# A change to a kernel

A Trainium2 kernel in Tile. Each change is traced through the code before it is run; then its result is given, and at the end why.

## The inputs

From the reference program:

~~~python
D_MODEL = 1024
BATCH = 1
SEQ = 1024
DEPTH = 1
GRID_W = 64
CTX_LEN = 256
LRU_WIDTH = 1280
LRU_BLOCKS = 16
LRU_BLOCK = LRU_WIDTH // LRU_BLOCKS
LRU_CONV = 4
LRU_C = 8.0
RWKV_HEAD = 64
RWKV_WIDTH = 1024
RWKV_HEADS = RWKV_WIDTH // RWKV_HEAD
LORA_W = 64
LORA_A = 64
LORA_G = 160
RWKV_IN = 3 * RWKV_WIDTH + 2 * LORA_W + 2 * LORA_A + LORA_G
N_IN = 2 * LRU_WIDTH + RWKV_IN + 2 * D_MODEL
D_FF = ((8 * D_MODEL // 3 + 255) // 256) * 256
RMS_EPS = 1e-6
GN_EPS = 64e-5
L2_EPS = 1e-12
kernel_name = 'hybrid_rglru_rwkv7_prefix_block'
~~~

The reference program's inputs, by name, type and shape:

~~~text
x: float32 [1, 1024, 1024]
c: float32 [1, 1024]
ctx: float32 [1, 256, 1024]
c_ctx: float32 [1024]
norm_mix_g: float32 [1, 1024]
norm_ffn_g: float32 [1, 1024]
w_mod: float32 [1, 1024, 6144]
b_mod: float32 [1, 6144]
w_in: float32 [1, 1024, 8096]
lru_conv_w: float32 [1, 2, 4, 1280]
lru_conv_b: float32 [1, 2, 1280]
lru_wa: float32 [1, 2, 16, 80, 80]
lru_ba: float32 [1, 2, 1280]
lru_wx: float32 [1, 2, 16, 80, 80]
lru_bx: float32 [1, 2, 1280]
lru_lambda: float32 [1, 2, 1280]
w_o_lru: float32 [1, 1280, 1024]
rwkv_mu: float32 [1, 2, 3488]
rwkv_w0: float32 [1, 2, 1024]
rwkv_w2: float32 [1, 2, 64, 1024]
rwkv_a0: float32 [1, 2, 1024]
rwkv_a2: float32 [1, 2, 64, 1024]
rwkv_g2: float32 [1, 160, 1024]
rwkv_k_k: float32 [1, 1024]
rwkv_k_a: float32 [1, 1024]
rwkv_r_k: float32 [1, 16, 64]
rwkv_ln_g: float32 [1, 1024]
rwkv_ln_b: float32 [1, 1024]
w_o_rwkv: float32 [1, 1024, 1024]
w_out: float32 [1, 1024, 1024]
w_ffn_in: float32 [1, 1024, 5632]
w_ffn_out: float32 [1, 2816, 1024]
norm_final_g: float32 [1024]
~~~

## The kernel

This version passes the check below. Parts that the changes do not touch are left out, as marked.

~~~python
import math
from contextlib import ExitStack
import concourse.bass as bass
import concourse.tile as tile
from concourse import mybir
from concourse._compat import with_exitstack
F32 = mybir.dt.float32
F32R = mybir.dt.float32r
AF = mybir.ActivationFunctionType
ALU = mybir.AluOpType
AX = mybir.AxisListType
PSUM = bass.MemoryType.PSUM
DRAM = bass.MemoryType.DRAM
P = 128
D = 1024
KD = D // P
SEQ = 1024
CTX = 256
T = SEQ + CTX
# ... lines 20 to 24 left out
NH = 16
NU = 2 * NH
NSTEP = T // 32
# ... lines 28 to 31 left out
NEGC0 = -C0
RMS_EPS = 1e-6
GN_EPS = 64e-5
L2_EPS = 1e-12
# ... lines 36 to 41 stand in the diff
    act_last = None
    def act(self, *a, **b):
        ins = self.nc.scalar.activation(*a, **b).ins
        if self.act_last is not None:
            self.tc.add_manual_dep(ins, self.act_last, NOSYNC, reason="table order")
        self.act_last = ins.name
def bcast(ap, axis, n):
    a = ap.unsqueeze(axis)
    shape = list(a.shape)
    shape[axis] = n
    return a.to_broadcast(shape)
def split(nc, hi, lo, src, eng=None):
    nc.scalar.copy(hi, src)
    (eng or nc.vector).tensor_tensor(lo, src, hi.bitcast(F32), ALU.subtract)
def split2(nc, hi, lo, src, eng=None):
    nc.vector.tensor_copy(hi, src)
    (eng or nc.vector).tensor_tensor(lo, src, hi.bitcast(F32), ALU.subtract)
def load_split(k, src, n, tag, eng=None):
    nc = k.nc
    raw = k.wpool.tile([P, n], F32, name="wraw_" + tag, tag="wraw", bufs=k.wbufs[0])
    k.wlast = nc.sync.dma_start(raw, src).ins.name
# ... lines 63 to 70 left out
def rstd_all(k, pool, psum, src, n, tag, bufs=2):
    nc = k.nc
    sq = pool.tile([P, KD, n], F32, name="sq_" + tag, tag="sq", bufs=bufs)
    nc.scalar.activation(sq, src, AF.Square)
    for m in (4, 2, 1):
        nc.gpsimd.tensor_tensor(sq[:, 0:m], sq[:, 0:m], sq[:, m:2 * m], ALU.add)
    ss = psum.tile([P, 512], F32, name="ss_" + tag, tag="ss", bufs=k.ssbufs)
    nc.tensor.matmul(ss[:, 0:n], k.ones, sq[:, 0], start=True, stop=True)
    rt = pool.tile([P, n], F32, name="rt_" + tag, tag="rt", bufs=2)
    nc.scalar.activation(rt, ss[:, 0:n], AF.Sqrt, bias=k.eps_rms, scale=1.0 / D)
    rs = pool.tile([P, n], F32, name="rs_" + tag, tag="rstd", bufs=5)
    nc.vector.reciprocal(rs, rt)
    return rs
def modulated(k, pool, src, rs, n, gs, sh, hi, lo, tag, aside=()):
    nc = k.nc
    for kk in range(KD):
        t = pool(kk) if callable(pool) else pool.tile([P, n], F32, name=f"mt_{tag}_{kk}", tag="mt", bufs=4)
        if kk in aside:
            nc.scalar.activation(t, src[:, kk], AF.Identity, scale=gs[:, kk:kk + 1])
# ... lines 90 to 94 left out
def in_order(k, dma):
    if k.dma_last is not None:
        k.tc.add_manual_dep(dma.ins, k.dma_last, NOSYNC, reason="order")
# ... lines 98 to 102 left out
    ps = psum.tile([P, 2, 2], F32, name=f"psmod{t}", tag="psmod", bufs=2)
# ... lines 104 to 133 left out
    k.ident = small(k, "ident", [P, P])
# ... lines 135 to 147 left out
def phase0_h(k):
    nc, A = k.nc, k.A
    with k.tc.tile_pool(name="p0", bufs=1) as pool, k.tc.tile_pool(name="ps0", bufs=1, space=PSUM) as ps:
        csb = silu_rows(k, pool, 2)
        xs, rs = {}, {}
# ... lines 153 to 163 left out
        sh = k.cpool.tile([P, 2, KD], F32, name="sh_mix")
# ... lines 165 to 170 left out
def inproj(k, m, ps, segs, mt=P, src=None):
    nc = k.nc
    src = k.A["w_in"][m] if src is None else src
# ... lines 174 to 192 left out
def phase_ux(k):
    nc = k.nc
    k.inbufs = 3
    with k.tc.tile_pool(name="pux", bufs=1) as pool, k.tc.tile_pool(name="psux", bufs=2, space=PSUM) as ps, \
            k.tc.tile_pool(name="pl1", bufs=1) as k.lpool1, k.tc.tile_pool(name="plru", bufs=4) as lp:
# ... lines 198 to 201 left out
        done = 0
        for m in range(10):
            outs = inproj(k, UX0 + m, k.psin, SEGS)
            u = pool.tile([P, T], F32, name=f"ux{m}", tag="ux")
# ... lines 206 to 213 left out
        fill = plain(k)
# ... lines 215 to 223 left out
                    zv = pool.tile([P, T], F32, name=f"zv{j}", tag="ux")
                    shift(k, zv, outs, V0 + j - R0)
                v_rows(k, pool, ps, zv, j)
        for _ in bg:
# ... lines 228 to 230 left out
NFILL = 15
# ... lines 232 to 236 left out
    for m, dst, i in jobs[start:]:
# ... lines 238 to 242 left out
def prio_next(k, g, off):
    with k.tc.high_priority(offset=off):
        next(g, None)
# ... lines 246 to 257 left out
    nc.scalar.activation(e, ab, AF.Exp, scale=-1.0)
# ... lines 259 to 279 left out
UQ = CTX + 3 + SEQ + 1
LGB = (4, 4, 3, 4)
LHB = 3
LDUP = 32
def lru_blocks(k, pool, ps):
# ... lines 285 to 290 left out
    def load(n):
        up = ups[n % NUP]
        for dst, src in ((slice(0, LB), slice(n * LB, (n + 1) * LB)), (slice(LB, P), slice(n * LB + LDUP, (n + 1) * LB))):
            nc.sync.dma_start(up[dst, 3:3 + CTX], k.ux_d[src, SEQ:T])
            nc.sync.dma_start(up[dst, 6 + CTX:6 + CTX + SEQ], k.ux_d[src, 0:SEQ])
        gw = pool.tile([P, 2, 2, 2, LB], F32R, name=f"gw{n}", tag="gw", bufs=2)
        for i in range(2):
            raw = pool.tile([P, 4 * LB], F32, name=f"gwr{n}_{i}", tag="gwr", bufs=1)
            nc.sync.dma_start(raw, k.A["lru_w"][n][:, i * 4 * LB:(i + 1) * 4 * LB])
            gf = gw[:, i].rearrange("p g d c -> p (g d c)")
            nc.scalar.copy(gf, raw)
            nc.gpsimd.tensor_scalar(raw, raw, k.lsel[:, 1:2], None, ALU.mult)
            nc.vector.scalar_tensor_tensor(gf, gf.bitcast(F32), k.lsel[:, 0:1], raw, ALU.mult, ALU.add)
        return up, gw
    def conv(n):
        up, gw = load(n)
        out = []
        for d in range(2):
            xc = pool.tile([P, UQ], F32, name=f"lxc{n}_{d}", tag="lxc", bufs=LGB[3])
# ... lines 310 to 347 left out
    nxt = conv(0)
    yield
    for n in range(LBLK):
        cur_, nxt = nxt, None
        if CEARLY and n + 1 < LBLK:
            nxt = conv(n + 1)
# ... lines 354 to 357 left out
        cur = []
        for d in range(2):
            xc = cur_[d][0]
# ... lines 361 to 364 left out
            for o in (0, 512):
                hl = parts(n, d, xc, o, 512)
# ... lines 367 to 373 left out
            hl = parts(n, d, xc, 1024, w)
# ... lines 375 to 383 left out
        for d in range(2):
            xc, r, gi, a = cur[d]
# ... lines 386 to 393 left out
        prev = cur
        if not CEARLY and n + 1 < LBLK:
            nxt = conv(n + 1)
# ... lines 397 to 409 left out
def shift(k, z, outs, m, base=0):
# ... lines 411 to 426 left out
    for n, mu, sh in (("cmu", k.mu, [P, 27]), ("cmu2", k.mu2, [LORA_G2, 1])):
# ... lines 428 to 442 left out
def kk_norm(k, pool, ps, zk, u, parts):
# ... lines 444 to 456 left out
    for o, n, j in parts:
        rx = k.prep.tile([P, 4, 2, 64], F32, name=f"krx{u}_{o}", tag="ksq", bufs=2)
        nc.scalar.copy(rx[:, 0:n // P], bcast(rr[:, o // P:o // P + n // P], 3, 64))
        pb = ps.tile([P, 512], F32, name=f"kpb{u}_{o}", tag="aux")
# ... lines 461 to 464 left out
def v_rows(k, pool, ps, zv, j):
    nc = k.nc
    for o, n in SEGS:
        nt = n // P
        vt = pool.tile([P, 4, P], F32, name=f"vt{j}_{o}", tag="vt")
        pv = ps.tile([P, 4, P], F32, name=f"pv{j}_{o}", tag="aux", bufs=1)
        for t in range(nt):
            nc.tensor.transpose(pv[:, t], zv[:, o + t * P:o + (t + 1) * P], k.ident)
        nc.scalar.copy(vt[:, 0:nt], pv[:, 0:nt])
        nc.sync.dma_start(k.v_d.rearrange("(t p) c -> p t c", p=P)[:, o // P:o // P + nt, j * P:(j + 1) * P], vt[:, 0:nt])
def step_of(d, c):
    lat = SEQ // 32
    c = c + 8 if c < lat else c - lat
    return c if d == 0 else (7 - c if c < 8 else 47 - c)
def steps(ap, d, c, n, by=1, base=0):
    a = step_of(d, c) - base
    return ap[a::(by if d == 0 else -by)][0:n]
def wkv_operands(k, pool, ps, u, zr, zk, kk, ws, bc):
# ... lines 483 to 486 left out
    def gates(i):
        j, o = place(i)
        sl = slice(o, o + n)
        wh, wl = ws(j)
        Gs, as_ = [], []
        for d in range(2):
            G = k.gpad[d][k.gturn % 2]
            lo_, hi_ = (0, 64) if d == 0 else (1, 65)
            pz = ps.tile([P, 2, n], F32, name=f"pz{j}_{o}_{d}", tag="pz", bufs=1)
            for g in range(2):
                for w in (wh, wl):
                    nc.tensor.matmul(pz[:, g], w[:, g, d], k.lora[g][d][:, sl], start=(w is wh), stop=(w is wl))
            k.act(G[:, :, lo_:hi_], pz[:, 0].rearrange("p (a b) -> p a b", b=64), AF.Sigmoid, bias=k.w0[:, d, j:j + 1])
            a = pool.tile([P, n], F32, name=f"av{j}_{o}_{d}", tag="av", bufs=4)
            k.act(a, pz[:, 1], AF.Sigmoid, bias=k.a0[:, d, j:j + 1])
            f = G.rearrange("p a b -> p (a b)")
# ... lines 503 to 506 left out
            Gs.append(G)
            as_.append(a)
        k.gturn += 1
        return Gs, as_
    def operands(i, Gs, as_):
        j, o = place(i)
# ... lines 513 to 535 stand in the diff
            (nc.gpsimd if 2 in POOLOPS else nc.vector).tensor_tensor(o16(kb, 0), c16(kd), c16(ep), ALU.mult)
            nc.vector.scalar_tensor_tensor(a, kk[:, sl], -1.0, a, ALU.mult, ALU.mult)
            (nc.gpsimd if 1 in POOLOPS else nc.vector).tensor_tensor(o16(kb, 1), c16(a), c16(ep), ALU.mult)
            for h in range(2):
                r = slice(64 * h, 64 * h + 64)
                s3 = lambda t: t.rearrange("p (e c s) -> p e c s", c=2, s=32)[r]
                e3 = lambda w: em[:, :, w].rearrange("p e (c s) -> p e c s", s=32)[r]
                nc.gpsimd.tensor_tensor(kr[r, :, :, h, 1], s3(kk[:, sl]), e3(inc), ALU.mult)
                if lat:
# ... lines 545 to 551 stand in the diff
            pt = ps.tile([P, 4, P], F32, name=f"pkt{j}_{o}_{d}", tag="aux")
            for e in range(4):
# ... lines 554 to 571 stand in the diff
            nc.gpsimd.tensor_tensor(kds[0], kds[0], zr[:, sl], ALU.mult)
            pbn = ps.tile([P, 2, 2], F32, name=f"pbn{j}_{o}", tag="aux")
            for t in range(2):
                nc.tensor.matmul(pbn[:, t], kds[0][:, t * P:(t + 1) * P], k.rkblk[:, j], start=True, stop=True)
            nc.vector.tensor_copy(k.bonus[:, o // P:o // P + 2, j], pbn)
    for grp in ((0, 1), (2, 3)):
        ready = [(i,) + gates(i) for i in grp]
        for r in ready:
            operands(*r)
            yield
def wkv_inverse(k, pool, u, bc):
    nc = k.nc
    ctx = u < 2
    bpt = pool.tile([P, 32, 32], F32, name=f"bp{u}", tag="bp", bufs=1)
    nc.vector.transpose(bpt[0:64], bc[0:64])
    nc.vector.transpose(bpt[64:P, :, ::-1], bc[64:P, ::-1, :])
# ... lines 588 to 590 left out
    yield
    for t in range(31):
# ... lines 593 to 597 left out
        if t % 8 == 7:
            yield
    xo = pool.tile([P, 32, 32], F32, name=f"xo{u}", tag="bp", bufs=1)
# ... lines 601 to 603 left out
    for g in range(4):
        d, c = g // 2, g % 2
        src = xo[32 * g:32 * g + 32]
# ... lines 607 to 615 stand in the diff
    nc = k.nc
    sub = lambda out, a, b: nc.vector.tensor_tensor(out, a, b.bitcast(F32), ALU.subtract)
    z, z2 = [pool.tile([mt, SEQ], F32, name=f"gd{mt}", tag="zr", bufs=2) for mt in (P, LORA_G2)]
    shift(k, z, inproj(k, GD0, pin, LAT), GD0 - R0)
    k.act(z, z, AF.Sigmoid)
    zh, zl = [pool.tile([P, SEQ], F32R, name="gz" + n, tag="km", bufs=2) for n in "hl"]
# ... lines 622 to 624 left out
    zs = pool.tile([P, SEQ], F32R, name="gzs", tag="bc", bufs=1)
    q = [slice(32 * i, 32 * i + 32) for i in range(4)]
# ... lines 627 to 634 left out
    for i in range(2):
        c = slice(i * 512, i * 512 + 512)
        gh, gl, gx = pool.tile([P, 512], F32R, name=f"g2h{i}", tag="kb", bufs=KBB), gl2[:, i], gx2[:, i]
# ... lines 638 to 645 left out
    for t in range(8):
        s = slice(t * P, (t + 1) * P)
        for c, (gh, gl, gx) in enumerate(gs):
            pg = (ps.tile([P, 512], F32, name=f"pgate{t}_{c}", tag="aux") if GAUX else pin.tile([P, 512], F32, name=f"pgate{t}_{c}", tag="in", bufs=k.inbufs))
# ... lines 650 to 656 stand in the diff
    nc = k.nc
    k.lora = []
    for g, m in enumerate((WD0, AD0)):
        outs = inproj(k, m, pin, SEGS)
        x = [cp.tile([P, T], F32R, name=f"lora{g}_{d}") for d in range(2)]
        for o, n, t in ((0, SEQ, "zr"), (SEQ, CTX, "av")):
# ... lines 663 to 666 left out
            c = slice(o, o + n)
            for d in range(2):
                a, b = [slice(64 * i, 64 * i + 64) for i in (d, 1 - d)]
# ... lines 670 to 672 left out
def phase_a2(k, hc):
    nc, A, tc = k.nc, k.A, k.tc
    k.inbufs = 3
    NUNIT = 2 + KD
    with tc.tile_pool(name="pprep", bufs=1) as k.prep, tc.tile_pool(name="pa2c", bufs=1) as cp, \
            tc.tile_pool(name="pa2", bufs=2) as pool, tc.tile_pool(name="psa2", bufs=2, space=PSUM) as ps, \
            ExitStack() as right:
# ... lines 680 to 690 stand in the diff
        k.gpad, k.gturn = [], 0
        for d in range(2):
            g = [cp.tile([P, 4, 65], F32, name=f"gpad{d}_{i}") for i in range(2)]
            for t in g:
                nc.gpsimd.memset(t[:, :, (64 if d == 0 else 0):][:, :, 0:1], 0.0)
            k.gpad.append(g)
        k.msk = cp.tile([P, 2, 64], F32, name="msk")
        nc.sync.dma_start(k.msk, A["wkv_mask"])
# ... lines 699 to 704 stand in the diff
                    invs.pop(0)
        def weights(j):
# ... lines 707 to 713 stand in the diff
            return ws[j]
        def prepare(u):
            zk = pool.tile([P, SEQ], F32, name=f"zk{u}", tag="zk", bufs=2)
# ... lines 717 to 726 left out
        fill = plain(k, NFILL)
        nd = FILLA
        for _ in range(FILLA):
            next(fill)
# ... lines 731 to 733 left out
                    return (b + (d - b) * (x - a) / (c - a)) * (26 - NFILL)
            return 26 - NFILL
        nxt = prepare(0)
# ... lines 737 to 742 stand in the diff
                    if u == 0:
# ... lines 744 to 759 stand in the diff
NEND = 1
SETV = 0
SETDVE = 0
XDVE = 40
XACT = 0
PACE = 1
MORE = (1, 2, 3)
NRD = 3
XPACE = 1
GNI = 1
# ... lines 770 to 794 stand in the diff
    return ap[i0:i1 + 1:i1 - i0] if i1 > i0 else ap[i0::i1 - i0][0:2]
# ... lines 796 to 896 stand in the diff
    nc, A = k.nc, k.A
    for q in range(2):
        sl = slice(q * 512, q * 512 + 512)
        hs = []
        for i in range(10):
            r = slice(i * P, (i + 1) * P)
# ... lines 903 to 912 left out
        for o in range(KD):
# ... lines 914 to 917 left out
            for c in (slice(0, 5 * P), slice(5 * P, 10 * P)):
# ... lines 919 to 923 left out
            for i in range(10):
                c = slice(i * P, (i + 1) * P)
                hi, lo = hs[i]
                for x, (w, h) in enumerate(((whi, hi), (whi, lo), (wlo, hi))):
                    ins = nc.tensor.matmul(p, w[:, c], h, start=(i + x == 0), stop=(i == 9 and x == 2)).ins
                    if k.pe_after is not None:
                        k.tc.add_manual_dep(ins, k.pe_after, NOSYNC, reason="pace")
                        k.pe_after = None
                    yield 1
            nc.vector.tensor_tensor(g, p, g, ALU.mult)
            nc.sync.dma_start(k.t1_d[o * P:(o + 1) * P, sl], g)
FILL0 = 0
LASTN = 2
CTXP = 8
CTXO = 1500
SETO = 1000
TAIL = 45
FILLAT = (3, 7)
COPYD = (1, 3)
CTXW = 1
POOLOPS = (0,)
# ... lines 945 to 989 stand in the diff
            k.pe_after = k.pe_last
            if next(fill, 0) == 0:
                break
        k.pe_after = None
def adaln_rest(k):
    nc, A = k.nc, k.A
    csb = k.gnp.tile([P, D], F32, name="csb1", tag="rows", bufs=2)
    nc.sync.dma_start(csb, bcast(A["c_rows"][0], 0, P))
    nc.scalar.activation(csb, csb, AF.Silu)
    for t in range(16, 48):
        wm = k.gnp.tile([P, D], F32, name=f"wmr{t}", tag="big", bufs=GBUFS)
        ins = nc.sync.dma_start(wm, A["w_modT"][t - 8]).ins
        pace(k, ins)
        nc.vector.scalar_tensor_tensor(wm, wm, 1.0, csb, ALU.mult, ALU.mult, accum_out=k.modv[:, t, 0:1])
        nc.vector.tensor_tensor(k.modv[:, t, 0:1], k.modv[:, t, 0:1], k.bmod[:, t:t + 1], ALU.add)
        yield
HALVES = ((2, 3, 4, 5), (0, 1, 6, 7))
HSEGS = (((256, 0, 512),), ((0, 0, 256), (768, 256, 256)))
def half_load(k, half, dst, src, paced=False):
    for t, c, w in HSEGS[half]:
        ins = k.nc.sync.dma_start(dst[..., c:c + w], src[..., t:t + w]).ins
        if paced:
            pace(k, ins)
def pace(k, ins):
    k.tc.add_manual_dep(ins, k.wlast, NOSYNC, reason="pace")
def norms(k, pool, ps):
    k.lng, k.lnb = [pool.tile([P, D], F32, name="c_" + n, tag="rows", bufs=2) for n in ("lng", "lnb")]
    k.nc.sync.dma_start(k.lng, k.A["rwkv_ln_g"])
    k.nc.sync.dma_start(k.lnb, k.A["rwkv_ln_b"])
    for tb, last in ((3, 27), (4, 27), (2, 31), (5, 31), (1, 35), (6, 35)):
        while k.step < last:
            yield
        yield from group_norm(k, pool, ps, tb)
GBUFS = 7
def group_norm(k, pool, ps, tb, out=None):
    nc = k.nc
    tok = slice(tb * P, (tb + 1) * P)
    half = 0 if tb in HALVES[0] else 1
    col = HALVES[half].index(tb) * P
    big = lambda nm: pool.tile([P, NH, 64], F32, name=f"{nm}{tb}", tag="big", bufs=GBUFS)
    sm = lambda nm: pool.tile([P, NH], F32, name=f"{nm}{tb}", tag=nm, bufs=1)
    flat = lambda t: t.rearrange("p a i -> p (a i)")
    y, v, g = big("gy"), big("gv"), big("gg")
    y1 = k.c1p.tile([P, NH, 64], F32, name="gy1_7") if tb == 7 else big("gy1")
    for t, src in ((v, k.v_d), (g, k.gate_d), (y, k.y_d[0]), (y1, k.y_d[1])):
        nc.sync.dma_start(flat(t), src[tok])
    yield
    nc.gpsimd.tensor_tensor(v, v, bcast(k.bonus[:, tb].rearrange("p j h -> p (j h)"), 2, 64), ALU.mult)
# ... lines 1038 to 1043 left out
    s, s2, rt, rs = sm("gs"), sm("gs2"), sm("grt"), sm("grs")
# ... lines 1045 to 1077 left out
def proj(k, ps, name, w, nk, xs, n=512):
    nc = k.nc
    p = ps.tile([P, 512], F32, name=name, tag="mm", bufs=5)
# ... lines 1081 to 1089 left out
def rwkv_out(k, half, rhl, mhl, back, ready):
    nc, pool = k.nc, k.c1p
    for o in range(KD):
        w = ready.pop(0) if ready else rwkv_weight(k, half, o)
        rows = slice(o * P, (o + 1) * P)
# ... lines 1095 to 1111 left out
def phase_c1(k):
# ... lines 1113 to 1118 left out
        for _ in range(n):
            while gens and next(gens[0], 0) == 0:
                gens.pop(0)
    with tc.tile_pool(name="c1p", bufs=1) as k.c1p:
# ... lines 1123 to 1151 left out
    k.sh = nrm.tile([P, KD], F32, name="sh_ffn")
# ... lines 1153 to 1156 left out
def modt(k, box, kk, tag):
    if kk % 4 == 0:
        box[0] = k.gnp.tile([P, 4, 256], F32, name=f"mt_{tag}_{kk}", tag="big", bufs=GBUFS)
# ... lines 1160 to 1169 left out
def rstd(k, ss, tag):
    rt = k.gnp.tile([P, 256], F32, name="rt_" + tag, tag="rt", bufs=1)
    k.nc.scalar.activation(rt, ss, AF.Sqrt, bias=k.eps_rms, scale=1.0 / D)
    rs = k.gnp.tile([P, 256], F32, name="rs_" + tag, tag="rstd", bufs=2)
    k.nc.vector.reciprocal(rs, rt)
    return rs
def ffn_norm(k, half):
    h = pieces(k, f"h{half}", "hb", 4)
    for s in range(2):
        sl, ho = slice(half * 512 + s * 256, half * 512 + s * 256 + 256), slice(s * 256, s * 256 + 256)
        rs = rstd_x1(k, sl, f"f{half}_{s}")
# ... lines 1181 to 1189 left out
def phase_c2(k):
    nc, A, tc = k.nc, k.A, k.tc
    with tc.tile_pool(name="pc2f", bufs=2) as pool:
# ... lines 1193 to 1205 left out
        for f0, nf in FGROUPS:
            ah, al = pieces(k, f"a{f0}", "ha", 2)
            wout = lambda o, x="": load_split(k, A["w_ffn_out"][o][:, f0 * P:(f0 + nf) * P], nf * P, f"fo{f0}_{o}" + x)
            for i, q in [(i, q) for i in range(nf) for q in range(2)] if f0 else FIRST:
                if q == 0 or (f0 == 0 and i < NQ):
                    ws = win(f0 + i, f"_{q}")
                up(f0 + i, i, ws, q, ah, al)
                if q and (i or f0):
                    for _ in range(MORE[2]):
                        next(k.mod, None)
            if f0 + nf < KF:
                for o in range(KD):
                    w = wout(o)
                    for q in range(2):
                        down(o, q * 512, 512, w, nf, ah, al, f0)
            else:
                wh, wl = pieces(k, "fol", "hb", 4)
                for o in range(KD):
                    raw = k.wpool.tile([P, nf * P], F32, name=f"wraw_l{o}", tag="wraw", bufs=k.wbufs[0])
                    nc.sync.dma_start(raw, A["w_ffn_out"][o][:, f0 * P:])
                    split(nc, wh[:, o, 0:nf * P], wl[:, o, 0:nf * P], raw)
                for c, n in LASTC:
                    ss = k.ps2.tile([P, 512], F32, name=f"ss_o{c}", tag="ss", bufs=2)
                    for o in range(KD):
                        down(o, c, n, (wh[:, o], wl[:, o]), nf, ah, al, f0)
                        x = k.x1[:, o, c:c + n]
                        sq = k.gnp.tile([P, 512], F32, name=f"sq_o{c}_{o}", tag="big", bufs=GBUFS)
                        nc.scalar.activation(sq[:, 0:n], x, AF.Square)
                        nc.tensor.matmul(ss[:, 0:n], k.ones, sq[:, 0:n], start=(o == 0), stop=(o == KD - 1))
                        nc.scalar.activation(x, x, AF.Identity, scale=k.gfin[:, o:o + 1])
                    phase_out(k, c, n, ss)
def phase_out(k, c0, n, ss):
    nc = k.nc
    for c in range(c0, c0 + n, 256):
        rs = rstd(k, ss[:, c - c0:c - c0 + 256], f"o{c}")
        t0 = (256, 512, 0, 768)[c // 256]
        for q in range(OUTQ):
            m = KD // OUTQ
            xn = k.gnp.tile([P, 4, 256], F32, name=f"xo{c}_{q}", tag="big", bufs=GBUFS)[:, 0:m]
            (nc.gpsimd if q in OUTP else nc.vector).tensor_tensor(xn, k.x1[:, m * q:m * q + m, c:c + 256], bcast(rs, 1, m), ALU.mult)
            nc.sync.dma_start(k.out.rearrange("(k p) t -> p k t", p=P)[:, m * q:m * q + m, t0:t0 + 256], xn)
def scratch(k):
# ... lines 1248 to 1250 left out
    k.lru_d = t("lru_d", [LRU, SEQ])
    k.uy_d = t("uy_d", [LRU, SEQ])
    k.gl_d = t("gl_d", [D, SEQ])
    k.gr_d = t("gr_d", [D, SEQ])
# ... lines 1255 to 1265 stand in the diff
def tile_hybrid_block(ctx: ExitStack, tc: tile.TileContext, A, out, stop=None, dump=None):
    k = Ctx()
    k.tc, k.nc, k.A, k.out = tc, tc.nc, A, out
    pool = lambda *a, **b: ctx.enter_context(tc.tile_pool(*a, **b))
    k.cpool = pool(name="cpool", bufs=1)
    k.dpool = pool(name="dpool", bufs=1, space=DRAM)
    scratch(k)
    def end(name, **arrs):
        if dump is not None and stop == name:
# ... lines 1275 to 1279 left out
    with ExitStack() as ha, ExitStack() as hc:
        k.hpool = hp = ha.enter_context(tc.tile_pool(name="hpool", bufs=1))
        cp = hc.enter_context(tc.tile_pool(name="hcp", bufs=1, side="right"))
        k.h = [[p.tile([P, KD, n], F32R, name=f"h{n}{x}") for x in ("hi", "lo")] for p, n in ((hp, SEQ), (cp, CTX))]
        k.wpool = ha.enter_context(tc.tile_pool(name="wpool", bufs=2))
# ... lines 1285 to 1287 left out
        k.evp = ha.enter_context(tc.tile_pool(name="evp", bufs=1))
        k.psin = ha.enter_context(tc.tile_pool(name="psin", bufs=1, space=PSUM))
        phase_ux(k)
        if end("ux", ux=k.ux_d):
# ... lines 1292 to 1294 left out
        if end("a2", gate=k.gate_d, v=k.v_d, kr=k.kr_d, bonus=k.bonus, pd=k.pd_d):
            return
    k.root = ctx
    k.gnbufs = 1
    phase_b(k)
    if end("b", y=k.y_d, lruh=k.lru_d, uy=k.uy_d, gl=k.gl_d, gr=k.gr_d):
# ... lines 1301 to 1305 left out
    k.ps = pool(name="psc", bufs=1, space=PSUM)
    k.ps2 = pool(name="psd", bufs=1, space=PSUM)
    k.gnbufs = k.ssbufs = 1
    phase_c1(k)
    if end("c1", x1=k.x1):
# ... lines 1311 to 1413 left out
~~~

## The check

Each version is built for the chip and then run in the instruction-level simulator with its race detector on. The run must end, and the outputs must be finite and agree with the reference within bounds. A version can fail by a data race, a semaphore race, a deadlock, NaN or inf, wrong values, a read of memory that it has not written, or a refusal by the build. The simulator fills memory that was never written with NaN and refuses most reads of bytes that still belong to an earlier tile. Tile gives a tile its slot at its first write; tiles of one tag take their slots in the order in which the code first writes them, while other ready work may be reordered; a deadlock over slots is found when the kernel is built.

## Change 1, to the kernel above

~~~diff
--- before.py
+++ after.py
@@ -36,6 +36,8 @@
 LAT = ((0, 512), (512, 512))
 CTXS = ((SEQ, CTX),)
 SEGS = LAT + CTXS
+GROUPS = ((0, 1), (1, 1), (2, 2))
+GROUP_OF = [g for g, (_, nq) in enumerate(GROUPS) for _ in range(2 * nq)]
 UX0, UY0, R0, K0, V0, WD0, AD0, GD0, GL0, GR0 = 0, 10, 20, 28, 36, 44, 45, 46, 47, 55
 NOSYNC = mybir.DependencyInfo(mybir.DependencyClass.NoSync, mybir.DependencyReason.DATA)
 class Ctx:
@@ -513,23 +515,25 @@
         lat = o < SEQ
         base = 8 if lat else 0
         s0 = o // 64
+        gr = GROUP_OF[j]
+        jl = j - 2 * GROUPS[gr][0]
         sl = slice(i * n, i * n + n)
         tl = lambda nm, d, b=4: pool.tile([P, n], F32, name=f"{nm}{j}_{o}_{d}", tag=nm, bufs=b)
         kds, kms = [], []
         for d in range(2):
             G, a = Gs[d], as_[d]
             ex, inc = (slice(1, 65), slice(0, 64)) if d == 0 else (slice(0, 64), slice(1, 65))
-            ep = tl("ep", d)
+            ep = tl("ep", d, EPB)
             k.act(ep.rearrange("p (a b) -> p a b", b=64), G[:, :, ex], AF.Exp, scale=NEGC0)
-            em = pool.tile([P, 4, 65], F32, name=f"em{j}_{o}_{d}", tag="em", bufs=4)
+            em = pool.tile([P, 4, 65], F32, name=f"em{j}_{o}_{d}", tag="em", bufs=EPB)
             k.act(em, G, AF.Exp, scale=C0)
-            k.act(k.pdec[:, d, s0:s0 + 4, j], G[:, :, 0 if d == 0 else 64], AF.Exp, scale=NEGC0)
+            k.act(k.pdec[:, d, j, s0:s0 + 4], G[:, :, 0 if d == 0 else 64], AF.Exp, scale=NEGC0)
             kd = tl("kd%d" % d, d, 2)
             nc.scalar.activation(kd, a, AF.Identity, bias=k.ka1[:, j:j + 1], scale=k.ka[:, j:j + 1])
             (nc.gpsimd if 0 in POOLOPS else nc.vector).tensor_tensor(kd, kd, zk[:, sl], ALU.mult)
             kds.append(kd)
             kb = pool.tile([P, 4, 2, 2, 32], F32, name=f"kb{j}_{o}_{d}", tag="kb", bufs=KBB)
-            kr = k.krs[k.krn % 3]
+            kr = k.krs[k.krn % NKR]
             k.krn += 1
             c16 = lambda t: t.rearrange("p (a b) -> p a b", b=32)
             o16 = lambda t, x: t[:, :, :, x].rearrange("p e c s -> p (e c) s")
@@ -545,7 +549,7 @@
                     nc.gpsimd.tensor_tensor(kr[r, :, :, h, 0], s3(zr[:, sl]), e3(ex), ALU.mult)
                 else:
                     nc.gpsimd.memset(kr[r, :, :, h, 0].rearrange("p e c s -> p (e c) s"), 0.0)
-                nc.sync.dma_start(steps(k.kr_d[not lat], d, o // 32, 8, 1, base)[:, :, d * NH + 2 * j + h].rearrange("s p f -> p s f"),
+                nc.sync.dma_start(steps(k.kr_d[gr][not lat], d, o // 32, 8, 1, base)[:, :, d, 2 * jl + h].rearrange("s p f -> p s f"),
                                   kr[r, :, :, h].rearrange("p e c x s -> p (e c) (x s)"))
             km = pool.tile([P, 4, 2, P], F32, name=f"km{j}_{o}_{d}", tag="km", bufs=2)
             kmh = km.rearrange("p e x (h i) -> p e x h i", h=2)
@@ -554,18 +558,18 @@
                 nc.tensor.transpose(pt[:, e], kb[:, e].rearrange("p c x s -> p (c x s)"), k.ident)
             nc.scalar.copy(km[:, :, 0], pt)
             kms.append((km, kmh, kb, kr))
-        pm = ps.tile([P, 2, 4, 2, 64], F32, name=f"pm{j}_{o}", tag="pm", bufs=1)
         for d, (km, kmh, kb, kr) in enumerate(kms):
+            pm = ps.tile([P, 4, 2, 64], F32, name=f"pm{j}_{o}_{d}", tag="pm", bufs=1)
             for e in range(4):
                 for c in range(2):
-                    nc.tensor.matmul(pm[64 * c:64 * c + 64, d, e].rearrange("p h f -> p (h f)"), kb[:, e, c].rearrange("p x s -> p (x s)"),
+                    nc.tensor.matmul(pm[64 * c:64 * c + 64, e].rearrange("p h f -> p (h f)"), kb[:, e, c].rearrange("p x s -> p (x s)"),
                                      kr[:, e, c].rearrange("p h x s -> p (h x s)"), start=True, stop=True)
             for c in range(2):
                 g = slice(64 * d + 32 * c, 64 * d + 32 * c + 32)
-                nc.scalar.copy(bc[g, :, 4 * i:4 * i + 4].rearrange("s t e h -> s e h t"), pm[64 * c + 32:64 * c + 64, d, :, :, 32:64])
-            nc.vector.tensor_tensor(kmh[:, :, 1], pm[:, d], bcast(bcast(k.msk[:, d], 1, 2), 1, 4), ALU.mult)
+                nc.scalar.copy(bc[g, :, 4 * i:4 * i + 4].rearrange("s t e h -> s e h t"), pm[64 * c + 32:64 * c + 64, :, :, 32:64])
+            nc.vector.tensor_tensor(kmh[:, :, 1], pm, bcast(bcast(k.msk[:, d], 1, 2), 1, 4), ALU.mult)
             for c in range(2):
-                nc.sync.dma_start(steps(k.kbm_d[not lat], d, o // 32 + c, 4, 2, base)[:, :, d * KD + j].rearrange("e r x f -> r e (x f)"),
+                nc.sync.dma_start(steps(k.kbm_d[gr][not lat], d, o // 32 + c, 4, 2, base)[:, :, d, jl].rearrange("e r x f -> r e (x f)"),
                                   km[64 * c:64 * c + 64].rearrange("p e x f -> p e (x f)"))
         if lat:
             nc.gpsimd.tensor_tensor(kds[0], kds[0], kds[1], ALU.add)
@@ -607,9 +611,10 @@
         for i in range(4 if ctx else 1):
             jj = 4 * u + i if ctx else u - 2
             ne = 4 if ctx else 16
-            rows = (k.xc_d if ctx else k.x_d)[64 * d + 32 * ((jj % 4) // 2):][0:32].rearrange("p s f -> s p f")
-            f0 = (jj // 4) * 128 + (jj % 2) * 64
-            dst = steps(rows, d, (32 if ctx else 0) + c, ne, 2, 0 if ctx else 8)[:, :, f0:f0 + 64].rearrange("e p f -> p e f")
+            gr = GROUP_OF[jj]
+            jl = jj - 2 * GROUPS[gr][0]
+            rows = k.x_d[gr][ctx][64 * d + 32 * (jl % 2):][0:32, jl // 2].rearrange("p s f -> s p f")
+            dst = steps(rows, d, (32 if ctx else 0) + c, ne, 2, 0 if ctx else 8).rearrange("e p f -> p e f")
             nc.sync.dma_start(dst, src[:, 2 * ne * i:2 * ne * (i + 1)].rearrange("p (e h) t -> p e (h t)", h=2))
     yield
 def gate(k, pool, pin, ps):
@@ -650,7 +655,7 @@
             for i, (x, g) in enumerate(((zh, gh), (zh, gl), (zl, gh), (zs, gx))):
                 nc.tensor.matmul(pg, x[:, s], g, start=(i == 0), stop=(i == 3))
             for h, tag in enumerate(("ep", "em")):
-                e = pool.tile([P, 260], F32, name=f"gate{t}_{c}_{h}", tag=tag, bufs=4)[:, 0:256]
+                e = pool.tile([P, 260], F32, name=f"gate{t}_{c}_{h}", tag=tag, bufs=EPB)[:, 0:256]
                 nc.scalar.copy(e, pg[:, h * 256:h * 256 + 256])
                 nc.sync.dma_start(k.gate_d[s, c * 512 + h * 256:][:, 0:256], e)
 def lora_inputs(k, cp, pool, pin):
@@ -680,11 +685,11 @@
         pin = k.psin
         k.c2pool = cp
         a2_consts(k)
-        k.pdec = cp.tile([P, 2, 20, KD], F32, name="pdec")
+        k.pdec = cp.tile([P, 2, KD, 20], F32, name="pdec")
         k.reset = cp.tile([P, 261], F32, name="reset")
         nc.gpsimd.memset(k.reset, 1.0)
         nc.gpsimd.memset(k.reset[:, ::65], 0.0)
-        k.krs, k.krn = [cp.tile([P, 4, 2, 2, 2, 32], F32, name=f"krs{i}") for i in range(3)], 0
+        k.krs, k.krn = [cp.tile([P, 4, 2, 2, 2, 32], F32, name=f"krs{i}") for i in range(NKR)], 0
         for t in k.krs:
             for h in range(2):
                 nc.gpsimd.memset(t[64 * h:64 * h + 64, :, :, 1 - h], 0.0)
@@ -699,6 +704,8 @@
         lora_inputs(k, cp, pool, pin)
         gate(k, pool, pin, ps)
         invs, ws = [], {}
+        k.turn = 0
+        chains, cdue = [], 0
         def turn(n):
             for _ in range(n):
                 while invs and next(invs[0], 0) == 0:
@@ -707,7 +714,7 @@
             if j not in ws:
                 raw = k.wpool.tile([P, 512], F32, name=f"lwr{j}_{len(ws)}", tag="wraw", bufs=2)
                 nc.sync.dma_start(raw, A["lora_w"][j])
-                w = [pool.tile([P, 2, 2, P], F32R, name=f"lw{x}{j}", tag="lw" + x, bufs=2) for x in "hl"]
+                w = [pool.tile([P, 2, 2, P], F32R, name=f"lw{x}{j}", tag="lw" + x, bufs=1) for x in "hl"]
                 split2(nc, *[t.rearrange("p g d c -> p (g d c)") for t in w], raw)
                 ws.clear()
                 ws[j] = w
@@ -737,6 +744,23 @@
         for u in range(NUNIT):
             cur = nxt
             bc = pool.tile([P, 32, 16, 2], F32, name=f"bc{u}", tag="bc", bufs=1)
+            if u == QPOOL:
+                qp = right.enter_context(tc.tile_pool(name="qp", bufs=1, side="right"))
+                qt = None
+            if u in QSTART:
+                for x in chains:
+                    for _ in x:
+                        pass
+                u0, cn, cdue = u, 0, 0
+                g = QSTART[u][0]
+                def psum(nm, s):
+                    if s == 0 and nm == "u" and not hasattr(k, "qps"):
+                        k.qps = ps.tile([P, 512], F32, name="qps", tag="qps", bufs=1)
+                    o, n = {"u": (0, 2), "x": (128, 2), "py": (128, 2), "pn": (256, 4)}[nm]
+                    return k.qps[:, o:o + 64 * n].rearrange("p (v f) -> p v f", f=64)
+                c = Chain(k, g, qp, QRING, psum, qt)
+                qt = c.tiles
+                chains = [c.steps()]
             for i, _ in enumerate(wkv_operands(k, pool, ps, u, *cur, weights, bc)):
                 if i == 0 and u + 1 < NUNIT:
                     nxt = prepare(u + 1)
@@ -744,16 +768,29 @@
                         hc.close()
                         ip = right.enter_context(tc.tile_pool(name="pinv", bufs=1, side="right"))
                 turn(2 if u + 1 < NUNIT else LASTN)
+                if chains:
+                    cdue += 161 / QSTART[u0][1]
+                    while cn < cdue:
+                        prio_next(k, chains[-1], QOFF)
+                        cn += 1
                 while nd < due(4 * u + i + 1):
                     next(fill, None)
                     nd += 1
             turn(100)
             invs.append(wkv_inverse(k, ip, u, bc.rearrange("p t a b -> p t (a b)")))
             turn(1)
-            if u == 1:
-                nc.sync.dma_start(k.pd_d[1], k.pdec[:, :, 16:20].rearrange("p d e j -> p d (e j)"))
+            if u > 1 and (u == NUNIT - 1 or GROUP_OF[u - 1] != GROUP_OF[u - 2]):
+                g = GROUP_OF[u - 2]
+                q0, nq = GROUPS[g]
+                nc.sync.dma_start(k.pd_d[g], k.pdec[:, :, 2 * q0:2 * q0 + 2 * nq])
+        for x in chains:
+            for _ in x:
+                pass
         turn(100)
-        nc.sync.dma_start(k.pd_d[0], k.pdec[:, :, 0:16].rearrange("p d e j -> p d (e j)"))
+NKR = 2
+EPB = 3
+QPOOL = 4
+QOFF = 0
 FILLA = 0
 FPTS = ((0, 0), (38, 1), (40, 1))
 UT = 0
@@ -770,25 +807,11 @@
 GAUX = 1
 EVB = 2
 NRING = 3
+QRING = 2
+YSB = 2
+PNB = 2
+QSTART = {5: (0, 8), 7: (1, 12)}
 ORDER = ([8, 9] + list(range(8)), [9, 8] + list(range(7, -1, -1)))
-def wkv_setup(k):
-    nc, bp = k.nc, k.bp
-    z = lambda n, sh: bp.tile(sh, F32, name=n)
-    k.ska = [z(f"ska{i}", [P, NU, 64]) for i in range(NRING)]
-    k.skb = [z(f"skb{i}", [P, NU, 64]) for i in range(NRING)]
-    for i, t in enumerate(k.ska):
-        nc.scalar.copy(t[0:64], bcast(k.ident[0:64, 0:64], 1, NU))
-    if not UT:
-        k.xbd = [z(f"xbd{i}", [P, 8, 4, 32]) for i in range(2)]
-        for t in k.xbd:
-            (nc.vector if SETDVE & 2 else nc.gpsimd).memset(t, 0.0)
-    k.tvu = [[z(f"tvu{a}_{i}", [P, 2, 8, 64]) for i in range(2)] for a in range(2)]
-    k.pb = z("pb", [P, 2, 20, KD])
-    for i, e in ((1, slice(16, 20)), (0, slice(0, 16))):
-        for d in range(2):
-            nc.sync.dma_start(k.pb[64 * d:64 * d + 64, :, e].rearrange("p h e j -> p h (e j)"),
-                              k.pd_d[i][:, d].rearrange("(h p) f -> p h f", p=64))
-    k.xc = {}
 def chunk(s, d):
     return ORDER[d][s // 4], (s % 4 if d == 0 else 3 - s % 4)
 def pair(ap, i0, i1):
@@ -796,101 +819,118 @@
 def chunk_id(s, d):
     b, c = chunk(s, d)
     return 4 * b + c
-def new_tvu(k, s, a):
-    nc = k.nc
-    src = pair(k.v_d.rearrange("(c s) f -> c s f", s=32), chunk_id(s, 0), chunk_id(s, 1))
-    t = k.tvu[a][s % 2]
-    nc.sync.dma_start(t[64:96].rearrange("p d h i -> p d (h i)"), src[:, :, a * 512:a * 512 + 512].rearrange("d s f -> s d f"))
-    return t
-def wkv_load(k, s):
-    nc = k.nc
-    ska, skb = k.ska[s % NRING], k.skb[s % NRING]
-    if s % 4 == 0:
-        xc = k.bpool.tile([P, 4, 2, 4, 32], F32, name=f"xc{s}", tag="xc", bufs=2)
-        nc.sync.dma_start(xc.rearrange("p n a v t -> p (n a v t)"), (k.x_d[:, s - 8:s - 4] if s >= 8 else k.xc_d[:, s:s + 4]).rearrange("p s f -> p (s f)"))
-        k.xc[s // 4] = xc
-    lat, c = s >= 8, s - 8 if s >= 8 else s
-    nc.sync.dma_start(skb[0:64].rearrange("p u f -> p (u f)"), k.kr_d[not lat][c].rearrange("r u f -> r (u f)"))
-    for x, t in ((1, skb), (0, ska)):
-        nc.sync.dma_start(t[64:P].rearrange("p (u h) f -> p u (h f)", h=2), k.kbm_d[not lat][c][:, :, x])
-def wkv_chain(k, a):
-    nc, pool, ps = k.nc, k.bpool, k.psb
-    def mm(*a, **b):
-        k.pe_last = nc.tensor.matmul(*a, **b, start=True, stop=True).ins.name
-    def copy(out, src):
-        (nc.vector.tensor_copy if k.turn % 5 in COPYD else nc.scalar.copy)(out, src)
-        k.turn += 1
-    unit = lambda d, i: d * NH + a * 8 + i
-    units = [(v, g, slice(32 * g, 32 * g + 32), g // 2, (g % 2) * 4 + v) for v in range(4) for g in range(4)]
-    def outputs(s, tvu):
-        if s < 8:
-            return
-        skb = k.skb[s % NRING]
-        py = k.psb2.tile([P, 4, 64], F32, name=f"py{s}_{a}", tag="py", bufs=1)
-        for v, g, gr, d, i in units:
-            mm(py[gr, v], skb[:, unit(d, i), 0:32], tvu[:, d, i])
-        ys = k.op.tile([P, 256], F32, name=f"ys{s}_{a}", tag="ys", bufs=4)
-        copy(ys, py.rearrange("p v i -> p (v i)"))
+class Chain:
+    def __init__(self, k, g, pool, ring, psum, tiles=None):
+        nc = k.nc
+        self.k, self.g, self.pool, self.ring, self.psum = k, g, pool, ring, psum
+        self.q0, self.nq = GROUPS[g]
+        self.nh = nh = 4 * self.nq
+        if tiles is None:
+            z = lambda n, sh: pool.tile(sh, F32, name=f"{n}_{g}")
+            sk = [z(f"sk{i}", [P, 2, 2, nh, 64]) for i in range(ring)]
+            for t in sk:
+                nc.scalar.copy(t[0:64, 0], bcast(bcast(k.ident[0:64, 0:64], 1, nh), 1, 2))
+            xb = [z(f"xb{i}", [P, 2 * self.nq, 4, 32]) for i in range(2)]
+            for t in xb:
+                nc.gpsimd.memset(t, 0.0)
+            tvu = [z(f"tvu{i}", [P, 2, nh, 64]) for i in range(2)]
+            for t in tvu:
+                nc.gpsimd.memset(t[96:P], 0.0)
+            pb = z("pb", [P, 2, 2 * self.nq, 20])
+            tiles = sk, xb, tvu, pb
+        self.tiles = tiles
+        self.sk, self.xb, self.tvu, self.pb = tiles
         for d in range(2):
-            r = 32 * chunk_id(s, d)
-            for h in range(2):
-                g = 2 * d + h
-                c = a * 512 + h * 256
-                nc.sync.dma_start(k.y_d[d, r:r + 32, c:c + 256], ys[32 * g:32 * g + 32])
-    cur, nxt, prev = None, new_tvu(k, 0, a), None
-    for t in k.tvu[a]:
-        (nc.vector if a < SETV else nc.gpsimd).memset(t[96:P], 0.0)
-    for s in range(NSTEP):
-        ska, skb = k.ska[s % NRING], k.skb[s % NRING]
-        if not UT:
-            xb = k.xbd[s % 2]
-        if a == 0 and not UT:
+            nc.sync.dma_start(self.pb[64 * d:64 * d + 64].rearrange("p h j e -> p h (j e)"),
+                              k.pd_d[g][:, d].rearrange("(h p) j e -> p h (j e)", p=64))
+        self.xc = {}
+        for s in range(ring):
+            self.load(s)
+    def load(self, s):
+        k, nc = self.k, self.k.nc
+        sk = self.sk[s % self.ring]
+        lat, c = s >= 8, s - 8 if s >= 8 else s
+        if s % 4 == 0:
+            xc = self.pool.tile([P, self.nq, 4, 64], F32, name=f"xc{self.g}_{s}", tag="xc", bufs=2)
+            nc.sync.dma_start(xc, k.x_d[self.g][not lat][:, :, c:c + 4])
+            self.xc[s // 4] = xc
+        nc.sync.dma_start(sk[0:64, 1], k.kr_d[self.g][not lat][c])
+        for x in range(2):
+            nc.sync.dma_start(sk[64:P, x].rearrange("p d (u h) f -> p (d u) (h f)", h=2), k.kbm_d[self.g][not lat][c][:, :, :, x].rearrange("p d u f -> p (d u) f"))
+    def new_tvu(self, s):
+        k, c = self.k, slice(self.q0 * 256, self.q0 * 256 + self.nh * 64)
+        src = pair(k.v_d.rearrange("(c s) f -> c s f", s=32), chunk_id(s, 0), chunk_id(s, 1))
+        t = self.tvu[s % 2]
+        k.nc.sync.dma_start(t[64:96].rearrange("p d h i -> p d (h i)"), src[:, :, c].rearrange("d s f -> s d f"))
+        return t
+    def steps(self):
+        k, nc, pool, nh, nq = self.k, self.k.nc, self.pool, self.nh, self.nq
+        nv = 2 * nq
+        def mm(*a, **b):
+            k.pe_last = nc.tensor.matmul(*a, **b, start=True, stop=True).ins.name
+        def copy(out, src):
+            (nc.vector.tensor_copy if k.turn % 5 in COPYD else nc.scalar.copy)(out, src)
+            k.turn += 1
+        units = [(v, g, slice(32 * g, 32 * g + 32), g // 2, v // 2 * 4 + (g % 2) * 2 + v % 2) for v in range(nv) for g in range(4)]
+        def outputs(s, tvu):
+            if s < 8:
+                return
+            sk = self.sk[s % self.ring]
+            py = self.psum("py", s)
+            for v, g, gr, d, i in units:
+                mm(py[gr, v], sk[:, 1, d, i, 0:32], tvu[:, d, i])
+            ys = pool.tile([P, nq, P], F32, name=f"ys{self.g}_{s}", tag="ys", bufs=YSB)
+            copy(ys.rearrange("p q f -> p (q f)"), py.rearrange("p v i -> p (v i)"))
+            for d in range(2):
+                r = 32 * chunk_id(s, d)
+                for b in range(2):
+                    g = 2 * d + b
+                    dst = k.y_d[d, r:r + 32, self.q0 * 256:(self.q0 + nq) * 256].rearrange("t (q b f) -> t q b f", b=2, f=P)[:, :, b]
+                    nc.sync.dma_start(dst, ys[32 * g:32 * g + 32])
+        cur, nxt, prev = None, self.new_tvu(0), None
+        for s in range(NSTEP):
+            sk, xb = self.sk[s % self.ring], self.xb[s % 2]
             for g in range(4):
                 gr = slice(32 * g, 32 * g + 32)
-                (nc.scalar.copy if s < XACT else nc.vector.tensor_copy if s < XDVE else nc.gpsimd.tensor_copy)(xb[gr, :, g], k.xc[s // 4][gr, s % 4].rearrange("p a v t -> p (a v) t"))
-        prev, tvu = cur, nxt
-        cur = tvu
-        ahead = lambda: new_tvu(k, s + 1, a) if s + 1 < NSTEP else None
-        if a == 1:
-            nxt = ahead()
-        t = ps.tile([P, 2, 4, 64], F32, name=f"ru{s}_{a}", tag="ru", bufs=2)
-        seen = slice(0 if s else 64, P)
-        for v, g, gr, d, i in units:
-            mm(t[gr, 0, v], skb[seen, unit(d, i), 32:64], tvu[seen, d, i])
-        r = pool.tile([P, 4, 64], F32, name=f"rs{s}_{a}", tag="rs", bufs=2)
-        copy(r, t[:, 0])
-        yield
-        if a == 0:
+                nc.vector.tensor_copy(xb[gr, :, g].rearrange("p (q h) t -> p q h t", h=2), self.xc[s // 4][gr, :, s % 4].rearrange("p q (h t) -> p q h t", h=2))
+            prev, cur = cur, nxt
+            tvu = cur
+            t = self.psum("u", s)
+            seen = slice(0 if s else 64, P)
+            for v, g, gr, d, i in units:
+                mm(t[gr, v], sk[seen, 1, d, i, 32:64], tvu[seen, d, i])
+            r = pool.tile([P, nv, 64], F32, name=f"rs{self.g}_{s}", tag="rs", bufs=1)
+            copy(r, t)
+            yield
             if s > 0:
                 outputs(s - 1, prev)
-            nxt = ahead()
+                k.step = s - 1
+                if s - 1 + self.ring < NSTEP:
+                    self.load(s - 1 + self.ring)
+            nxt = self.new_tvu(s + 1) if s + 1 < NSTEP else None
             yield
-        for v, g, gr, d, i in units if UT else ():
-            mm(t[gr, 1, v], k.xc[s // 4][gr, s % 4, a, v], r[gr, v])
-        for v in range(0 if UT else 4):
-            mm(t[:, 1, v], xb[:, a * 4 + v].rearrange("p a b -> p (a b)"), r[:, v])
-        for g in range(4):
-            copy(tvu[96:P, g // 2, g % 2 * 4:g % 2 * 4 + 4], t[32 * g:32 * g + 32, 1])
-        yield
-        if nxt is not None:
-            pn = (k.psb2 if a and s >= 8 else ps).tile([P, 8, 64], F32, name=f"pn{s}_{a}", tag="pn", bufs=1)
-            for i in range(8):
+            t = self.psum("x", s)
+            for v in range(nv):
+                mm(t[:, v], xb[:, v].rearrange("p a b -> p (a b)"), r[:, v])
+            for g in range(4):
+                dst = tvu[96:P, g // 2].rearrange("p (q b h) f -> p q b (h f)", b=2, h=2)[:, :, g % 2]
+                copy(dst, t[32 * g:32 * g + 32].rearrange("p (q h) f -> p q (h f)", h=2))
+            yield
+            if nxt is not None:
+                pn = self.psum("pn", s)
+                for i in range(nh):
+                    for d in range(2):
+                        mm(pn[64 * d:64 * d + 64, i], sk[0 if s else 64:P, 0, d, i], tvu[0 if s else 64:P, d, i])
                 for d in range(2):
-                    mm(pn[64 * d:64 * d + 64, i], ska[0 if s else 64:P, unit(d, i)], tvu[0 if s else 64:P, d, i])
-            for d in range(2):
-                h = slice(64 * d, 64 * d + 64)
-                nt = nxt[0:64, d]
-                if s % 2 == 0:
-                    copy(nt, pn[h])
-                else:
-                    b1, c1 = chunk(s + 1, d)
-                    pv = k.pb[h, :, b1 * 2 + c1 // 2, a * 4:a * 4 + 4].rearrange("p h j -> p j h")
-                    nc.vector.tensor_tensor(nt.rearrange("p (j h) i -> p j h i", h=2), pn[h].rearrange("p (j h) i -> p j h i", h=2), bcast(pv, 3, 64), ALU.mult)
-        yield
-        if a == 1:
-            outputs(s, tvu)
+                    h = slice(64 * d, 64 * d + 64)
+                    nt = nxt[0:64, d]
+                    if s % 2 == 0:
+                        copy(nt, pn[h])
+                    else:
+                        b1, c1 = chunk(s + 1, d)
+                        pv = self.pb[h, :, :, b1 * 2 + c1 // 2].rearrange("p h j -> p j h")
+                        nc.vector.tensor_tensor(nt.rearrange("p (j h) i -> p j h i", h=2), pn[h].rearrange("p (j h) i -> p j h i", h=2), bcast(pv, 3, 64), ALU.mult)
             yield
-    if a == 0:
         outputs(NSTEP - 1, cur)
         yield
 def lru_out(k, pool, ps):
@@ -945,45 +985,35 @@
 def phase_b(k):
     tc = k.tc
     k.gnp = k.root.enter_context(tc.tile_pool(name="gnp", bufs=1, side="right"))
-    with tc.tile_pool(name="bp", bufs=1) as k.bp, tc.tile_pool(name="olp", bufs=1) as op, \
-            tc.tile_pool(name="psc1", bufs=1, space=PSUM) as k.psb, tc.tile_pool(name="psc2", bufs=1, space=PSUM) as k.psb2, \
+    with tc.tile_pool(name="bp", bufs=1) as bp, tc.tile_pool(name="olp", bufs=1) as op, \
+            tc.tile_pool(name="psc1", bufs=1, space=PSUM) as psa, tc.tile_pool(name="psc2", bufs=1, space=PSUM) as psb, \
             tc.tile_pool(name="pso", bufs=1, space=PSUM) as pso:
-        k.bpool = k.bp
-        k.op = op
         fill = lru_out(k, op, pso)
         k.pe_after = None
-        done = 0
-        for _ in range(FILL0):
-            next(fill)
+        box = [None]
+        def psum(nm, s):
+            if nm == "u":
+                box[0] = psa.tile([P, 2, 4, 64], F32, name=f"ru{s}", tag="ru", bufs=2)
+            if nm in "ux":
+                return box[0][:, "ux".index(nm)]
+            if nm == "pn":
+                return psa.tile([P, 8, 64], F32, name=f"pn{s}", tag="pn", bufs=PNB)
+            return psb.tile([P, 4, 64], F32, name=f"py{s}", tag="py", bufs=1)
         with tc.high_priority(offset=SETO):
-            wkv_setup(k)
-            for s in range(NRING):
-                wkv_load(k, s)
-        k.turn = 0
-        halves = [wkv_chain(k, a) for a in range(2)]
-        for s in range(NSTEP + 1):
-            for i, a in enumerate((0, 0, 1, 0, 1, 1, 0, 1)):
-                if s == 0 and i in (2, 4) or s == NSTEP and i not in (1, 2, 4):
-                    continue
-                if s < CTXP:
-                    prio_next(k, halves[a], CTXO)
-                else:
-                    next(halves[a])
-                if i == 4 and s - 1 + NRING < NSTEP:
-                    wkv_load(k, s - 1 + NRING)
-                if i == 4:
-                    k.step = s - 1
-                if i == 4 and s == 28:
-                    back = norms(k, k.gnp, pso)
-                if (s, i) >= (28, 4):
+            ch = Chain(k, 2, bp, NRING, psum)
+        done, n = 0, 0
+        back = None
+        for _ in ch.steps():
+            n += 1
+            k.pe_after = k.pe_last
+            while done < (480 - TAIL) * n / (4 * NSTEP + 1):
+                next(fill, None)
+                done += 1
+            k.pe_after = None
+            if k.step >= 27:
+                back = back or norms(k, k.gnp, pso)
+                for _ in range(2):
                     next(back, None)
-                k.pe_after = k.pe_last
-                if i in FILLAT:
-                    at = s + (FILLAT.index(i) + 1) / len(FILLAT)
-                    while done < (480 - FILL0 - TAIL) * (at + CTXW * min(at, 8)) / (NSTEP + 8 * CTXW):
-                        next(fill, None)
-                        done += 1
-                k.pe_after = None
         for _ in back:
             pass
         while True:
@@ -1255,11 +1285,11 @@
     k.gate_d = t("gate_d", [SEQ, D])
     k.rw_d = t("rw_d", [2, 2, P, KD, 512])
     k.v_d = t("v_d", [T, D])
-    k.kr_d = [t(f"kr{i}_d", [n, 64, NU, 64]) for i, n in enumerate((NSTEP - 8, 8))]
-    k.kbm_d = [t(f"kbm{i}_d", [n, 64, NH, 2, P]) for i, n in enumerate((NSTEP - 8, 8))]
-    k.xc_d = t("xc_d", [P, 8, 256])
-    k.x_d = t("x_d", [P, NSTEP - 8, 256])
-    k.pd_d = [t(f"pd{i}_d", [P, 2, n * KD]) for i, n in enumerate((16, 4))]
+    per = lambda nm, sh: [[t(f"{nm}{g}_{i}_d", sh(n, nq)) for i, n in enumerate((NSTEP - 8, 8))] for g, (_, nq) in enumerate(GROUPS)]
+    k.kr_d = per("kr", lambda n, nq: [n, 64, 2, 4 * nq, 64])
+    k.kbm_d = per("kbm", lambda n, nq: [n, 64, 2, 2 * nq, 2, P])
+    k.x_d = per("x", lambda n, nq: [P, nq, n, 64])
+    k.pd_d = [t(f"pd{g}_d", [P, 2, 2 * nq, 20]) for g, (_, nq) in enumerate(GROUPS)]
     k.t1_d = t("t1_d", [D, SEQ])
     k.y_d = t("y_d", [2, SEQ, D])
 @with_exitstack
~~~

### Trace

1. Hunks, in order.
 - Constants: `GROUPS`, `GROUP_OF` = [0,0,1,1,2,2,2,2].
 - `operands`: `ep`/`em` bufs to `EPB`=3, `pdec` axes swapped, `krs` ring 3 to 2, `kr_d`/`kbm_d` indexed by group, `pm` one bank per d.
 - `wkv_inverse`: destination `x_d[gr][ctx]`.
 - `gate`: bufs `EPB`.
 - `phase_a2`: `pdec` shape, `NKR`, `k.turn`, `lw` bufs 1, pool `qp`, PSUM tile `qps`, chains for groups 0 and 1 at u=5 and u=7, `pd_d` stores per group.
 - Chain code: `wkv_setup`, `wkv_load`, `wkv_chain` become class `Chain`; `k.step` is now set inside `steps`.
 - `phase_b`: one chain for group 2; `norms` is started by `k.step >= 27`.
 - `scratch`: DRAM shapes per group.

2. Group indices. j=0,1 give group 0 with jl=0,1; j=2,3 give group 1; j=4..7 give group 2 with jl=0..3. `kr_d` takes `2 * jl + h` of 4*nq heads: at most 3 of 4, or 7 of 8. `kbm_d` takes jl of 2*nq. In bounds.

3. X layout. The store puts jl at partitions 64d+32*(jl%2), block jl//2, columns (h t). The load gives `xb[gr, 2q+h, g]`, with g=2d+jl%2. The unit index is `v // 2 * 4 + (g % 2) * 2 + v % 2` = 4(jl//2)+2(jl%2)+h = 2jl+h, the local head. The `tvu[96:P]` copy with (q b h) gives the same head, and so does the `y_d` view (q b f) with f=128. Group columns are 0:256, 256:512 and 512:1024. These agree.

4. Decay. `pdec` is written at [d, j, s0:s0+4], s0 from 0 to 19. The stores fire at u=3 (g=0, j 0:2), u=5 (g=1, j 2:4) and u=9 (g=2, j 4:8). u=2 and u=4 do not fire, because `GROUP_OF[1]==GROUP_OF[0]` and `GROUP_OF[3]==GROUP_OF[2]`. `pb` reads (h p) j e, in the order stored. At u=9 the `or` short-circuits before `GROUP_OF[8]` is needed for the list pair.

5. Do the early chains read before the writes? Chain 0 starts at u=5 and needs inverses 0 to 3. Unit 4 runs `turn(100)` before appending its own, so inverse 3 has ended. Chain 1 at u=7 needs inverse 5, which has ended by `turn(100)` of unit 6. `pd_d[1]` was stored at the end of unit 5. `v_d` comes from `phase_ux`. Each is written in time.

6. Ring. `QRING`=2: slots 0 and 1 are loaded at the start. Step s loads step s+1 into the slot of s-1, after `outputs(s - 1)`. At s=1, load(2) goes to slot 0; at s=38, load(39) goes to slot 1; at s=39, 40 is refused. xc(8) arrives at step 7, when the readers of xc(0), steps 0 to 3, are already traced. The generator yields 4*40+1 = 161 times, matching `161 / QSTART[u0][1]` over 8 and 12 yields.

7. PSUM in `phase_a2`. `in` 3, `aux` 2, `pz` 1, `pm` now 512 floats = 1, `qps` 1: 8 banks, as far as the printed tags show. Within `qps`, u is 0:128, x and py 128:256, pn 256:512. Every chain matmul has start and stop, so no partial sum is lost when `first_mm` clears the bank's bits. The row ranges 64:128 (s=0) and 0:128 share the bank. The Trainium skill (PSUM page) warns about different row tiles writing one bank. Between u(0) and x(0) lies the copy to `r`, and between pn(0) and u(1) the copy into `nxt`, so they are ordered. Is x(0) before pn(0) a problem? pn reads `tvu[64:P]`, which includes rows 96:128 copied from x. Ordered too. In `phase_b`: ru 2, pn 2, py 1 = 5, the former count.

8. Smaller rings. `krs` with 2 slots: d=0 and d=1 take different ones, and both are read inside the same `operands` call. `pm` of d=0 is read by its copies and the mask multiply before d=1 writes. `lw` bufs 1: `ws.clear()` drops the old pair after its matmuls are traced. Nothing here holds a slot for a later writer.

9. SBUF of `qp`: sk 8192, xb 2048, tvu 4096, pb 320, xc 2048, ys 1024, rs 512, about 18 KiB. Savings: 4096 (krs), 4096 (lw), 1024+1040 (ep, em), about 10 KiB. The total cannot be formed, since most pools are partly left out.

10. `k.step` in `phase_b`. Writers printed: only `k.step = s - 1` in `Chain.steps`, under `if s > 0`. Chain 0 and chain 1 are exhausted in `phase_a2` (`for x in chains: for _ in x: pass`), so their last write, at s=39, leaves `k.step` = 38. Neither `Chain.__init__` nor `phase_b` resets it, and the lines printed between `end("a2")` and `phase_b(k)` set only `k.root` and `k.gnbufs`.

11. What does the stale 38 do? First trip of `for _ in ch.steps()`: n=1, chain 2 is at s=0 after its `r` copy. `if k.step >= 27` reads 38 >= 27, true, so `back = norms(...)` and two `next` calls follow. `norms` loads `lng` and `lnb`, takes (3, 27), finds `while k.step < last` false, and enters `group_norm(3)`. Up to its first yield this traces `(y, k.y_d[0]), (y1, k.y_d[1])` with `src[tok]`: rows 384:512, all 1024 columns. The new value 0 comes only at s=1, between n=5 and n=6. So trips 1 to 5 all see 38 and give ten calls.

12. Who has written those bytes? Columns 0:512 come from chains 0 and 1. Columns 512:1024 are written only by group 2, whose `outputs` returns for s<8; for block 3 it writes at s=20..23 (d=0) and s=24..27 (d=1), which is what the 27 encodes. At trip 1 none is traced. Could dependency tracking repair it? A read traced before the write gives write-after-read: the later `y_d` store waits for the load. So the load sees never-written DRAM on every schedule. The old code started `norms` at `s == 28`, i=4, with the counter of the same chain.

13. Consequence. The scratch bytes are NaN in the simulator. The loads of `y` and `y1` of the group norm for token block 3, heads 8 to 15, read them. The accesses are ordered, so this is not a race. The tiles `y` and `y1` are themselves written by the loads, so no SBUF byte is stale. The unwritten source shows itself as NaN in the values.

14. Weighing. The stale `k.step` is certain on every schedule and is met as soon as `phase_b` runs. A lack of SBUF for `qp` is possible only, as its total is not visible. Forecast: the build completes, then NaN arises from `y_d` columns 512:1024 read before group 2 wrote them; a report as an unwritten read is the nearest alternative.

Verdict before the run: it produces NaN or inf (chance of passing: 4 in 100).

### Result

The version produced NaN or inf.

~~~text
NonfiniteError: y_d_90 has 65536 nan elements, 50%
~~~

## Trying a fix

Steps 10 to 12 found this fault. The message's 65536 NaN are 128 tokens by 512 columns, half of the 128 by 1024 `y_d` block that `group_norm` loads, as group 2's columns 512:1024 are unwritten. `phase_b` must clear the inherited `k.step` of 38 before its first trip.

~~~diff
--- before.py
+++ after.py
@@ -1004,4 +1004,5 @@
         done, n = 0, 0
         back = None
+        k.step = -1
         for _ in ch.steps():
             n += 1
~~~

With `k.step` at -1, `norms` starts only when group 2's own chain reaches 27, after `outputs(27)` is traced, so both directions of blocks 3 and 4 are written. The later blocks keep their limits of 31 and 35, and the last value, 38, lets `back` finish. The patch takes no memory. The later start changes the order of writes into the shared slots, and a wrong value or race further on may have been hidden; both look less likely than a pass. Chance of passing: 85 in 100.

The patched version passed the check.

The pass confirms that `k.step = -1` cures the fault: group 2's own progress now opens the gate. It shows nothing on a chip, where the patched version was not run. Nothing of the change is given up; `norms` loses only a start that read too early. The reset could as well stand in `Chain.__init__`, which builds every chain before its steps are taken.

## Why change 1 failed

The rule comes from the code: a counter that opens a read must, when it is tested, tell the progress of the chain whose writes are read; one shared by several chains serves if it is reset in between. Before the change no printed line set it ahead of `phase_b`, and `norms` was created by the loop's own index. A store traced after a load of the same bytes can only wait behind it. The NaN fill is the check's; on a chip (not run) the same order would load whatever the DRAM held, so the norm could be wrong there too.

The trace in hindsight. The forecast was right, and by the real cause; steps 10 to 12 decided it. Recounted: 4 × 40 + 1 = 161 yields, and n=5 is the last trip that sees the old counter, so ten calls.

Step 4 is false in "s0 from 0 to 19": `s0 = o // 64` takes 0, 4, 8, 12 and 16; only the slice reaches 19.

Step 5 is false in that chain 0 needs inverses 0 to 3: inverse 1 holds the context part of j=4 to 7, which is group 2, so chain 0 needs inverses 0, 2 and 3. Its conclusion stands. Step 12's "the counter of the same chain" is not exact for the old code: the loop of `phase_b` set the counter for two half chains, at a point where both had traced `outputs(s - 1)`.

Step 9's sum is 18240 bytes. Its 1024 and 1040 for `ep` and `em` are too small: `gate` takes tiles of 260 floats under the tags `ep` and `em` from the same pool, and a tag's slot has the size of its largest tile, padded to 32 bytes, so each slot is 1056 bytes and the saving is 10304, not 10256. Its doubt about space, and step 7's PSUM total, rested partly on left-out lines; the run got past the build, which settles both. Step 8 on `lw` also leaned on left-out lines. The patched version keeps these parts.

To carry over. When a progress counter that gates reads moves into a class or generator now instantiated several times, list every instance that writes it and check its value when the next consumer first tests it.
